# A change to a kernel

A Trainium2 kernel in raw Bass. Each change is traced through the code before it is run; then its result is given, and at the end why.

## The inputs

From the reference program:

~~~python
D_MODEL = 1024
BATCH = 1
SEQ = 512
DEPTH = 1
GRID_W = 64
CTX_LEN = 256
N_MIX_GROUPS = 4
D_GROUP = D_MODEL // N_MIX_GROUPS
D_MIX = N_MIX_GROUPS * D_GROUP
A_HEADS = 4
A_QK = 32
A_V = D_GROUP // A_HEADS
Q_BLOCK = 128
ROPE_BASE = 10000.0
B_HEADS = 4
B_DIM = D_GROUP // B_HEADS
WIN_R = 8
WIN_C = 16
POOL_SIZES = (2, 4, 8, 16)
POOL_CH = D_GROUP // len(POOL_SIZES)
HY_CH = D_GROUP
HY_ORDER = 2
HY_SHORT = 3
HY_BANDS = 16
HY_EMB = 1 + 2 * HY_BANDS
HY_HIDDEN = 64
HY_SIN_FREQ = 1.0
HY_MIN_DECAY = math.log(1e-2) / 1.5
HY_MAX_DECAY = math.log(1e-2) / 0.3
D_IN = 2 * A_HEADS * 2 * A_QK + A_HEADS * A_V + 3 * B_HEADS * B_DIM + D_GROUP + (HY_ORDER + 1) * HY_CH
N_EXPERTS = 16
N_EXPERT_GROUPS = 4
TOPK_GROUPS = 1
TOP_K = 2
D_EXPERT = 512
EPS = 1e-6
F32 = jnp.float32
ATTN_HEADS = 8
KV_HEADS = 2
Q_PER_KV = ATTN_HEADS // KV_HEADS
HEAD_DIM = 64
D_ATTN = ATTN_HEADS * HEAD_DIM
D_KV = KV_HEADS * HEAD_DIM
WINDOW = 128
BLOCK = 128
NUM_BUCKETS = 32
D_SSM = 512
def setup_inputs(seed=0):
    out = dict(first_inputs(seed))
    for name, value in second_inputs(seed + 1).items():
        if name != "x":
            out[name + "_2"] = value
    return out
def setup_inputs(seed=0):
    import zlib
    import numpy as np
    out = dict(_drawn_inputs(seed))
    spreads = {}
    factors = {'a_lambda': 8.0,
     'b_rpb': 8.0,
     'norm_gain_2': 8.0,
     'b_gate_2': 8.0,
     'attn_sink_2': 8.0,
     'rel_bias_table_2': 3.624,
     'ssm_a_re_2': 64.0,
     'ssm_a_im_2': 47.6,
     'ssm_log_dt_2': 49.744,
     'ssm_b_re_2': 64.0,
     'ssm_b_im_2': 64.0,
     'ssm_c_re_2': 64.0,
     'ssm_c_im_2': 64.0,
     'b_glu_2': 39.57}
    for name, (base, spread) in spreads.items():
        noise = np.random.default_rng([zlib.crc32(name.encode()), seed]).standard_normal(out[name].shape)
        drawn = base * np.exp(spread * noise) if base else spread * noise
        out[name] = jnp.asarray(drawn.astype(out[name].dtype))
    for name, factor in factors.items():
        out[name] = (out[name] * factor).astype(out[name].dtype)
    return out
~~~

## The kernel

This version passes the check below. Parts that the changes do not touch are left out, as marked.

~~~python
from contextlib import ExitStack
import math
import numpy as np
import concourse.bass as bass
from concourse import mybir
F32 = mybir.dt.float32
F32R = mybir.dt.float32r
ALU = mybir.AluOpType
ACT = mybir.ActivationFunctionType
AX_X = mybir.AxisListType.X
P = 128
D = 1024
KD = D // P
T = 512
C = 256
TC = T + C
QT = T // P
KT = TC // P
EPS = 1e-6
SLAB = 4096
RING = 3
# ... lines 22 to 36 left out
EXPERTS, EGROUPS, PER_GROUP = 16, 4, 4
DE = 512
PICKS = 2
OVER_MAX = (PICKS * T - 1) // P
# ... lines 41 to 75 left out
def turns(a, n):
    if a != "b":
        yield from [("s", 0, c) for c in range(2 if a == "a" else 1)]
    for i in range(n + 1):
        ahead, behind = i + 1 < n and not (a == "b" and i == 0), i >= 1
# ... lines 81 to 104 left out
        key = SECOND_CONV[turn[1]]
# ... lines 106 to 109 left out
def units_of_block_one():
# ... lines 111 to 124 left out
        u += [unit_of(a, turn) for turn in turns(a, QT * HEADS)]
        if a == "b":
            u += [((a, "ot", QT - 1), "act")]
# ... lines 128 to 134 stand in the diff
        self.at, self.released = {}, {}
        self.order = [k for k, _ in units]
        self.by = dict(units)
        assert len(self.by) == len(units)
        count = {"act": 0, "dve": 0}
        for n, (key, engine) in enumerate(units):
# ... lines 141 to 206 left out
def two_blocks(nc, xT_d, ctxT_d, slabs_d, vec_d, row_d, small_d, tab_d, bias_b_d, moe_d, g_bias_d, ssm_B_d,
               ssm_C_d, u_scr, y_scr, stream_rows, y_rows, prep_scr, gate_scr, zs_scr, out_d):
    U = Units(units_of_block_one() + units_after_moe())
    slab_at = {k: n for n, k in enumerate(SLABS)}
    with ExitStack() as ctx:
# ... lines 212 to 218 left out
        def sem(name):
            return ctx.enter_context(nc.semaphore(name))
        PS = ctx.enter_context(nc.psum_tensor("PS", [P, 2 * PSLOTS, 512], F32))
        xT = sb("xT", [P, KD, T])
        gsq, gain4, nst = sb("gsq", [P, KD, 2]), sb("gain4", [P, KD]), sb("nst", [P, 2, QT])
        hT = sb("hT", [P, KD, TC])
        ring = sb("ring", [P, RING, SLAB])
# ... lines 226 to 230 left out
        ada_sel = sb("ada_sel", [P, 2])
        gain1 = sb("gain1", [P, 8, 2])
        gain2 = sb("gain2", [P, 8])
        rstd = sb("rstd", [P, TC])
# ... lines 235 to 244 left out
        def region(start, shape):
            n = int(np.prod(shape))
            assert start + n <= arena.shape[1], (start, shape)
            names = "abcd"[:len(shape)]
            flat = arena[:, start:start + n]
            if len(shape) == 1:
                return flat
            return flat.rearrange(f"p ({' '.join(names)}) -> p {' '.join(names)}",
                                  **{c: s for c, s in zip(names, shape)})
# ... lines 254 to 298 left out
        ring_flat = ring[:].rearrange("p a b -> p (a b)")
# ... lines 300 to 306 left out
        ssm_p = rstd[:, 0:15 * 2 * GP].rearrange("p (a b) -> p a b", a=15)
# ... lines 308 to 319 left out
        gain_diag, shift_diag, shift_rows = region(4096, [KD, P]), region(5120, [KD, P]), region(6144, [D])
        rt_tab = region(26816, [P + 2 * EXPERTS + OVER_MAX + QT + P])
# ... lines 322 to 327 stand in the diff
        moe_hi = region(8192, [QT, D])
        taken = region(12288, [D])
# ... lines 330 to 335 left out
        y_tile = region(15872, [D])
# ... lines 337 to 411 left out
        def rounded(x):
            return bass.AP(twin[x.tensor.name], x.offset, x.ap)
        def as_float(x):
            return rounded(x).bitcast(F32)
        def split_weights(n):
            if n < N_GATE:
                half = gate_half(n // 2).rearrange("p (k c) -> p k c", k=KD)
# ... lines 419 to 456 left out
        s_act_read = sem("s_act_read")
# ... lines 458 to 492 left out
        s_mean = sem("s_mean")
# ... lines 494 to 498 left out
        s_o = sem("s_o")
        s_pool_d = sem("s_pool_d")
# ... lines 501 to 513 stand in the diff
        s_taken_tr = sem("s_taken_tr")
        s_taken_hi, s_taken_lo = sem("s_taken_hi"), sem("s_taken_lo")
        s_moe_hi = [sem(f"s_moe_hi{j}") for j in range(3)]
        s_moe_lo = [sem(f"s_moe_lo{j}") for j in range(3)]
# ... lines 518 to 563 left out
        s_moe_w = [sem(f"s_moe_w{j}") for j in range(3)]
# ... lines 565 to 572 left out
        def bank(key, half):
            return PS[:, 2 * U.slot(key) + half, :]
        def both(key):
            s = U.slot(key)
            return PS[:, 2 * s:2 * s + 2, :].rearrange("p a b -> p (a b)")
        def banks_free(eng, key):
            was = U.before(key)
            if was is not None:
                eng.wait_ge(s_act_read if U.by[was] == "act" else s_dve_read, U.released[was])
        def read(eng, key):
            eng.wait_ge(s_act_read if U.by[key] == "act" else s_dve_read, U.released[key])
# ... lines 584 to 597 left out
        def _(sp):
# ... lines 599 to 601 left out
            sp.dma_start(ada_sel[:], tab_d["ada_sel"]).then_inc(s_small, 16)
# ... lines 603 to 606 left out
            def load(n):
# ... lines 608 to 613 left out
                sp.dma_start(ring[:, slot, cols], slabs_d[n, :, cols]).then_inc(s_slab[slot], 16)
# ... lines 615 to 621 left out
            def load_late(key):
                n = slab_at[key]
                sp.dma_start(ring[:, SLOT_OF[n], :], slabs_d[n]).then_inc(s_slab[SLOT_OF[n]], 16)
# ... lines 625 to 631 left out
            sp.dma_start(xT[:], xT_d).then_inc(s_x, 16)
# ... lines 633 to 635 left out
            sp.dma_start(tie_t[:], tab_d["tie"]).then_inc(s_tie_in, 16)
# ... lines 637 to 650 left out
            def stack(to, of, parts):
                for h in range(2):
                    for c in range(2):
                        rows = slice(64 * h + 32 * c, 64 * h + 32 * c + 32)
                        for b in parts:
                            sp.dma_start(as_float(to[32 * b:32 * b + 32, 2 * h + c:2 * h + c + 5:4]),
                                         as_float(of[rows])).then_inc(s_stack, 16)
# ... lines 658 to 665 left out
            sp.dma_start(y_rows[P * EXPERTS:], tab_d["no_token"].broadcast_to([P * OVER_MAX, D])).then_inc(s_y_clear, 16)
# ... lines 667 to 685 left out
                sp.dma_start(y_back[q], y_scr[P * q:P * q + P].rearrange("p (a n) -> p a n", a=2)).then_inc(s_yback, 16)
            filled(sp, ("wo", 1))
            for n in range(2):
# ... lines 689 to 697 stand in the diff
                return sp.value_load(expert_i[0:1, bass.ds(j, 1)], min_val=0, max_val=EXPERTS - 1)
            def load_w1_w3(j):
                e = expert_of(j)
                sp.wait_ge(s_moe_lo[0], 2 * j)
                sp.dma_start(ring[:, 0], moe_d[bass.ds(3 * e, 1)].rearrange("a p c -> p (a c)")).then_inc(s_moe_w[0], 16)
                sp.wait_ge(s_moe_lo[1], 2 * j)
                sp.dma_start(ring[:, 1], moe_d[bass.ds(3 * e + 1, 1)].rearrange("a p c -> p (a c)")).then_inc(s_moe_w[1], 16)
            def load_w2(j):
# ... lines 706 to 712 stand in the diff
            last = expert_of(tiles - 1)
            sp.wait_ge(s_moe_lo[0], 2 * tiles)
            sp.dma_start(ring[:, 0], moe_d[bass.ds(3 * last + 2, 1)].rearrange("a p c -> p (a c)")).then_inc(s_moe_w[0], 16)
            sp.wait_ge(s_moe_lo[1], 2 * tiles)
            load(N_BEFORE_MOE)
            sp.wait_ge(s_moe_lo[2], 2 * tiles - 2)
            load(N_BEFORE_MOE + 1)
            sp.wait_ge(s_moe_lo[2], 2 * tiles)
            load(N_BEFORE_MOE + 2)
            sp.wait_ge(s_moe_y, tiles)
# ... lines 723 to 785 left out
        def _(pool):
# ... lines 787 to 805 left out
            for q in range(Q_SSM):
# ... lines 807 to 815 left out
                pool.dma_start(prep_at(q, "D"), prep_D.rearrange("p a b -> p (a b)")).then_inc(s_out_ed, 16)
            pool.wait_ge(s_qk_hi, 3)
            nc.gpsimd.tensor_tensor(rounded(q_lo_b), q_b.rearrange("p j (i c) -> p j i c", c=256), as_float(q_hi_b),
                                    ALU.subtract).then_inc(s_qk_lo, 1)
            pool.wait_ge(s_qk_hi, 4)
            nc.gpsimd.tensor_tensor(rounded(k_lo_b), k_b, as_float(k_hi_b), ALU.subtract).then_inc(s_qk_lo, 1)
# ... lines 822 to 826 left out
            for level, half in enumerate((1, 1, 2, 4)):
# ... lines 828 to 830 left out
                else:
                    a, b, lo, hi = src[:, :, lo:hi - 2 * half], src[:, :, lo + 2 * half:hi], lo + half, hi - half
# ... lines 833 to 842 left out
                pool.wait_ge(s_pool, n)
                nc.gpsimd.tensor_tensor(pool_d[rows, group, :], pool_d[rows, group, :],
# ... lines 845 to 853 stand in the diff
                pool.indirect_dma_start(out=taken, out_offset=None, in_=stream_rows,
                                        in_offset=bass.IndirectOffsetOnAxis(ap=at_, axis=0)).then_inc(s_taken, 16)
# ... lines 856 to 858 left out
            with pool.Fori(0, tiles) as j:
                pool.wait_ge(s_taken_tr, j + 1)
                pool.wait_ge(s_taken, 16 * j + 16)
                nc.gpsimd.tensor_copy(tile_i, tokens_i[:, bass.ds(j + 1, 1)]).then_inc(s_tile_i, 1)
# ... lines 863 to 865 left out
            pool.wait_ge(s_rows, 16 * tiles + 16 * QT)
            pool.sem_inc(s_pool_go, 1)
            pool.wait_ge(s_route, 2)
            for t in range(QT):
                for side, to in enumerate((moe_y, moe_hi)):
                    pool.indirect_dma_start(out=to[:, t], out_offset=None, in_=y_rows,
                                            in_offset=bass.IndirectOffsetOnAxis(ap=row_i[:, side, t:t + 1], axis=0)
# ... lines 873 to 878 left out
            def load_rotations(q):
                pool.dma_start(ssm_E.rearrange("p a b c -> p (a b c)"), prep_at(q, "E")).then_inc(s_ed, 16)
                pool.dma_start(ssm_D.rearrange("p a b -> p (a b)"), prep_at(q, "D")).then_inc(s_ed, 16)
# ... lines 882 to 912 left out
            for half in range(2):
                pool.wait_ge(s_ba, 4 * half + 4)
                gates_back(1, 4 * half)
        @block.scalar
        def _(act):
            steps = [0]
            def then(ins):
                steps[0] += 1
                ins.then_inc(s_act, 1)
                act.wait_ge(s_act, steps[0])
# ... lines 923 to 926 left out
            def ada_copy(j):
# ... lines 928 to 930 left out
                nc.scalar.activation(ada_row, bank(("ada", j), 0), ACT.Copy).then_inc(s_act_read, 1)
# ... lines 932 to 937 left out
            def root(job, x):
                act.wait_ge(s_mean, job)
                nc.scalar.activation(x, x, ACT.Sqrt).then_inc(s_root, 1)
# ... lines 941 to 945 left out
            def spectrum(f):
                filled(act, ("spec", f))
                nc.scalar.activation(spec[:, f].rearrange("p a b -> p (a b)"), both(("spec", f)),
                                     ACT.Copy).then_inc(s_act_read, 1)
# ... lines 950 to 952 left out
            for k in range(KD):
                if k % 4 == 0:
                    spectrum(k // 4)
                nc.scalar.activation(sq[:, k, 0:T], xT[:, k], ACT.Square).then_inc(s_sq, 1)
# ... lines 957 to 962 left out
            for k in range(KD):
                act.wait_ge(s_hmul, 2 * k + 2)
                nc.scalar.activation(hT[:, k, 0:T], hT[:, k, 0:T], ACT.Identity,
                                     bias=mod[:, k, 0:1]).then_inc(s_h, 1)
                nc.scalar.activation(hT[:, k, T:TC], hT[:, k, T:TC], ACT.Identity,
                                     bias=mod[:, k, 1:2]).then_inc(s_h, 1)
            def copy_unit(key, dst, src, scale=1.0):
                filled(act, key)
                nc.scalar.activation(dst, src, ACT.Copy, scale=scale).then_inc(s_act_read, 1)
# ... lines 972 to 977 left out
            nc.scalar.activation(ssm_p[:, 10], ssm_p[:, 0], ACT.Exp, scale=float(STEP)).then_inc(s_ssm_e, 1)
# ... lines 979 to 1003 left out
            for c in range(6):
                nc.scalar.activation(hy_u[:, c], hy_raw[:, c, 1:T + 1], ACT.Identity, bias=V("short_b", c, c + 1),
                                     scale=V("short_w", 6 + c, 7 + c)).then_inc(s_conv0, 1)
# ... lines 1007 to 1011 left out
            nc.scalar.activation(rounded(q_hi_a), q_a, ACT.Copy).then_inc(s_qk_hi, 1)
            act.wait_ge(s_conv, 6)
            copy_unit(("u_tr", 0), hy_tm.rearrange("p a b -> p (a b)"), both(("u_tr", 0)))
            nc.scalar.activation(rounded(k_hi_a), by_256(k_a), ACT.Copy).then_inc(s_qk_hi, 1)
            act.wait_ge(s_lam, 1)
            nc.scalar.activation(lam[:, 2:4], lam[:, 0:2], ACT.Exp).then_inc(s_lam_e, 1)
            def out_tr(a, qt):
# ... lines 1019 to 1021 left out
                nc.scalar.activation(mixT[:, first:first + 2, P * qt:P * qt + P],
                                     bank(key, 0)[:, 0:2 * P].rearrange("p (a b) -> p a b", a=2),
                                     ACT.Copy).then_inc(s_act_read, 1)
            def high_b(i):
                if i == 9:
                    act.wait_ge(s_stack, 16 * 32)
                    read(act, ("bk_ctx",))
                    nc.scalar.activation(rounded(q_hi_b), q_b.rearrange("p j (i c) -> p j i c", c=256),
                                         ACT.Copy).then_inc(s_qk_hi, 1)
                if i == 11:
                    filled(act, ("fwd", 1, QT - 1))
                    nc.scalar.activation(rounded(k_hi_b), k_b, ACT.Copy).then_inc(s_qk_hi, 1)
            n = QT * HEADS
            for a in ("a", "b"):
                base = 0 if a == "a" else 2 * n
                for turn in turns(a, n):
                    key, reader = unit_of(a, turn)
                    i = turn[-1]
                    if turn[0] == "s":
# ... lines 1041 to 1045 left out
                        nc.scalar.activation(prob_a[:, i % 2, c] if a == "a" else prob_b[i % 2], both(key)[:, 0:TC], ACT.Exp,
                                             bias=stat[:, j % 8, 0:1], scale=1.0,
                                             accum_out=stat[:, j % 8, 1:2]).then_inc(s_act_read, 1)
                    elif turn[0] == "s_b":
# ... lines 1050 to 1053 left out
                        nc.scalar.activation(prob_b[turn[1]], both(key)[:, 0:TC], ACT.Exp, bias=stat[:, j % 8, 0:1], scale=1.0,
                                             accum_out=stat[:, j % 8, 1:2]).then_inc(s_act_read, 1)
                    elif turn[0] == "t":
# ... lines 1057 to 1061 left out
                        nc.scalar.activation(probT_a if a == "a" else probT_b, both(key)[:, 0:TC], ACT.Copy).then_inc(s_act_read, 1)
                    elif turn[0] == "conv":
                        if key[0] == "u_tr":
                            copy_unit(key, hy_tm.rearrange("p a b -> p (a b)"), both(key))
# ... lines 1066 to 1068 left out
                    elif turn[0] == "ot_a":
                        filled(act, key)
                        nc.scalar.activation(mixT[:, 0:2], both(key).rearrange("p (a b) -> p a b", a=2),
                                             ACT.Copy).then_inc(s_act_read, 1)
                    elif turn[0] == "ot":
                        out_tr(a, i)
                if a == "a":
                    root(3, o_root[:])
# ... lines 1077 to 1080 left out
            for g in range(2):
                ins = nc.scalar.activation(mixT[:, 4 + g], bank(key, g), ACT.Copy, scale=V("pool_scale", g, g + 1))
            ins.then_inc(s_act_read, 1)
            act.wait_ge(s_rt_w, 2)
            for out, scale in ((shift_diag, mod[:, 24:32, 0]), (gain_diag, gain2[:])):
                for k in range(KD):
# ... lines 1087 to 1092 stand in the diff
                if again:
                    act.wait_ge((s_w1x, s_w3x, s_moe_y)[n], j)
                for c in range(2):
                    cols = slice(2048 * c, 2048 * c + 2048)
                    nc.scalar.activation(rounded(moe_w_hi[n][:, cols]), ring[:, n, cols], ACT.Copy).then_inc(s_moe_hi[n], 1)
            for k in range(KD):
                act.wait_ge(s_x1, k + 1)
                nc.scalar.activation(sq_2[:, k], xT[:, k], ACT.Square).then_inc(s_sq, 1)
# ... lines 1101 to 1108 stand in the diff
            for t in range(QT):
                copy_unit(("h_tr", t), h_rows[:, t], both(("h_tr", t)), rt_rstd[:, t:t + 1])
            act.wait_ge(s_route, 1)
            tiles = act.value_load(tiles_i[0:1, 0:1], min_val=0, max_val=OVER_MAX) + EXPERTS
            act.wait_ge(s_y_clear, 16)
            def moe_y_out(j, first=False):
# ... lines 1115 to 1119 left out
                nc.scalar.activation(y_tile, PS[:, 6:8, :].rearrange("p a b -> p (a b)"), ACT.Copy).then_inc(s_y_act, 1)
                act.wait_ge(s_y_act, j + 1)
                act.dma_start(y_rows[bass.ds(P * j, P), :], y_tile).then_inc(s_rows, 16)
            def gT_high(j):
                act.wait_ge(s_moe_gtr, j + 1)
                nc.scalar.activation(rounded(moe_gT_hi.rearrange("p a b -> p (a b)")), PS[:, 4, :],
                                     ACT.Copy).then_inc(s_moe_gT_hi, 1)
            def moe_tile(j, behind):
                act.wait_ge(s_taken_tr, j + 1)
                if behind >= 1:
# ... lines 1130 to 1136 stand in the diff
                if behind >= 1:
                    moe_high(1, j)
                act.wait_ge(s_w1x, j + 1)
# ... lines 1140 to 1145 stand in the diff
                        act.wait_ge(s_rows, 16 * QT)
                    moe_high(2, j - 1, behind >= 2)
            moe_tile(0, 0)
            moe_tile(1, 1)
            with act.Fori(2, tiles) as j:
                moe_tile(j, 2)
            act.wait_ge(s_moe_w[0], 16 * tiles + 16)
            act.wait_ge(s_w1x, tiles)
            for c in range(2):
                cols = slice(2048 * c, 2048 * c + 2048)
                nc.scalar.activation(rounded(moe_w_hi[0][:, cols]), ring[:, 0, cols], ACT.Copy).then_inc(s_moe_hi[2], 1)
            moe_y_out(tiles - 2)
            gT_high(tiles - 1)
            moe_y_out(tiles - 1)
            def in2_high(n):
# ... lines 1161 to 1165 left out
                nc.scalar.activation(rounded(in_hi[n % 3]), in2_weights(n), ACT.Copy).then_inc(s_in_hi, 1)
            for n in range(3):
                in2_high(n)
# ... lines 1169 to 1175 stand in the diff
            def in2_unit(key):
                if key[0] == "q":
                    copy_unit(key, q_g[:, 2 * key[1]:2 * key[1] + 2], two(key), B_SCALE)
                elif key[0] == "kv":
                    filled(act, key)
                    nc.scalar.activation(v_T, bank(key, 1), ACT.Copy)
                    nc.scalar.activation(k_g[:, 0], bank(key, 0), ACT.Copy)
                    nc.scalar.activation(k_g[0:64, 1], bank(key, 0)[64:128], ACT.Copy)
                    nc.scalar.activation(k_g[64:128, 1], bank(key, 0)[0:64], ACT.Copy).then_inc(s_act_read, 1)
                elif key[0] == "u":
                    copy_unit(key, u_T[:, 2 * key[1]:2 * key[1] + 2], two(key))
                    if key[1] == 0:
                        copy_unit(("v_tr",), v_g.rearrange("p a b -> p (a b)"), bank(("v_tr",), 0))
                else:
                    z = z_a if key[0] == "za" else z_s
                    filled(act, key)
                    nc.scalar.activation(z[:, 2 * key[1]:2 * key[1] + 2], two(key), ACT.Silu).then_inc(s_act_read, 1)
# ... lines 1193 to 1198 left out
            def high(n):
# ... lines 1200 to 1209 left out
                nc.scalar.activation(rounded(w_hi[:, n % 2, 0:w.shape[1]]), w, ACT.Copy).then_inc(s_w_hi, 1)
            def gate_raw(n):
# ... lines 1212 to 1215 left out
                nc.scalar.activation(gate_stage[:, c], bank(key, 0), ACT.Identity,
                                     bias=V("b_gate", KD * c + m, KD * c + m + 1)).then_inc(s_act_read, 1)
# ... lines 1218 to 1220 left out
            def z_high(c):
# ... lines 1222 to 1225 left out
                nc.scalar.activation(rounded(z_hi[c]), z_a[:, c], ACT.Copy).then_inc(s_z_hi, 1)
            def ssm_step(kind, q, j=None):
# ... lines 1228 to 1230 left out
                elif kind == "kern":
# ... lines 1232 to 1236 left out
                    ins.then_inc(s_act_read, 1)
                elif kind == "sv":
# ... lines 1239 to 1245 left out
                    ins.then_inc(s_act_read, 1)
                else:
# ... lines 1248 to 1253 left out
                    ins.then_inc(s_act_read, 1)
            unsaved = []
            for round_, turn in enumerate_rounds(n):
# ... lines 1257 to 1275 left out
                if turn[0] == "s":
# ... lines 1277 to 1281 left out
                    for c in range(2):
                        ins = nc.scalar.activation(g_prob[:, i % 2, c, 0:cols], bank(key, c)[:, 0:cols], ACT.Exp,
                                                   bias=st[:, c:c + 1], accum_out=st[:, 2 + c:3 + c])
                    ins.then_inc(s_act_read, 1)
                elif turn[0] == "t":
# ... lines 1287 to 1289 left out
                    nc.scalar.activation(g_probT[:, :, 0:cols], two(key, cols), ACT.Copy).then_inc(s_act_read, 1)
# ... lines 1291 to 1300 left out
            for j in range(2):
                key = ("glu", j)
                filled(act, key)
                for c in range(2):
                    ins = nc.scalar.activation(glu_s[:, 2 * j + c], bank(key, c), ACT.Sigmoid,
                                               bias=V("b_glu", 2 * j + c, 2 * j + c + 1))
                ins.then_inc(s_act_read, 1)
                high(N_GATE + j)
            for c in range(4):
                act.wait_ge(s_ssm_out, c + 1)
                nc.scalar.activation(rounded(u_hi[:, c]), u_y[:, c], ACT.Copy).then_inc(s_u_hi, 1)
# ... lines 1312 to 1318 left out
            def merged_high(m):
                act.wait_ge(s_merged, m + 1)
                nc.scalar.activation(rounded(merged_hi[:, m]), merged[:, m], ACT.Copy).then_inc(s_m_hi, 1)
# ... lines 1322 to 1328 left out
            for n in range(N_GATE + 10 + KD, N_SPLIT):
                high(n)
            for k in range(KD):
                act.wait_ge(s_x3, k + 1)
                nc.scalar.activation(sq2[:, k], xT[:, k], ACT.Square).then_inc(s_sq, 1)
            root(6, rstd[:, 0:T])
        @block.vector
        def _(dve):
            steps = [0]
            def then(ins):
                steps[0] += 1
                ins.then_inc(s_dve, 1)
                dve.wait_ge(s_dve, steps[0])
# ... lines 1342 to 1379 left out
            for t in range(QT):
# ... lines 1381 to 1383 left out
                nc.vector.tensor_tensor(even_odd[:, 1, t], filt[:, t, :, 0], filt[:, t, :, 1],
                                        ALU.subtract).then_inc(s_eo, 1)
# ... lines 1386 to 1393 left out
            nc.vector.tensor_scalar(fnorm[:], bank(key, 0)[:, 0:8:2], EPS, None, ALU.add).then_inc(s_dve_read, 1)
            read(dve, key)
            dve.sem_inc(s_mean, 1)
# ... lines 1397 to 1399 left out
            def norm(key, n):
# ... lines 1401 to 1404 left out
                dve.sem_inc(s_mean, 1)
            def inverse(job, x):
                dve.wait_ge(s_root, job)
                then(nc.vector.reciprocal(x, x))
# ... lines 1409 to 1412 left out
            for k in range(KD):
                nc.vector.scalar_tensor_tensor(out=hT[:, k, 0:T], in0=xT[:, k], scalar=gain1[:, k, 0:1],
                                               in1=rstd[:, 0:T], op0=ALU.mult, op1=ALU.mult).then_inc(s_hmul, 1)
                nc.vector.scalar_tensor_tensor(out=hT[:, k, T:TC], in0=hT[:, k, T:TC], scalar=gain1[:, k, 1:2],
                                               in1=rstd[:, T:TC], op0=ALU.mult, op1=ALU.mult).then_inc(s_hmul, 1)
# ... lines 1418 to 1625 left out
            def low_part(n, x, hi, lo):
                dve.wait_ge(s_qk_hi, n + 1)
                nc.vector.tensor_tensor(rounded(lo), x, as_float(hi), ALU.subtract).then_inc(s_qk_lo, 1)
# ... lines 1629 to 1675 left out
            def mean_a():
# ... lines 1677 to 1679 left out
                nc.vector.tensor_scalar(o_root[:], o_root[:], 1.0 / VD, EPS, ALU.mult, ALU.add).then_inc(s_mean, 1)
# ... lines 1681 to 1720 left out
            dve.wait_ge(s_router_in, 16)
            experts = [P, KD, EXPERTS]
# ... lines 1723 to 1728 stand in the diff
                                    ALU.mult).then_inc(s_rt_w, 1)
            def moe_low(n, j):
                for c in range(2):
                    cols = slice(2048 * c, 2048 * c + 2048)
                    dve.wait_ge(s_moe_hi[n], 2 * j + c + 1)
                    nc.vector.tensor_tensor(rounded(moe_w_lo[n][:, cols]), ring[:, n, cols], as_float(moe_w_hi[n][:, cols]),
                                            ALU.subtract).then_inc(s_moe_lo[n], 1)
            for j in range(4):
                key = ("wo", j)
                filled(dve, key)
                for c in range(2):
                    m = 2 * j + c
                    ins = nc.vector.scalar_tensor_tensor(out=xT[:, m], in0=bank(key, c), scalar=mod[:, 16 + m, 0:1],
                                                         in1=xT[:, m], op0=ALU.mult, op1=ALU.add)
                    if c:
                        ins.then_inc(s_dve_read, 1)
                        read(dve, key)
                        dve.sem_inc(s_x1, 1)
# ... lines 1747 to 1758 stand in the diff
                                    ALU.mult).then_inc(s_dve_read, 1)
            read(dve, ("rt",))
            then(nc.vector.tensor_tensor(rt_logit, rt_logit, rt_const[:, None, :].broadcast_to(by_expert), ALU.add))
# ... lines 1762 to 1767 stand in the diff
            then(nc.vector.tensor_tensor(rt_score, rt_score, rt_a[:, 0:QT, None].broadcast_to([P, QT, EXPERTS]), ALU.mult))
            then(nc.vector.tensor_tensor(rt_sel, rt_score, R("router_b")[:, None, :].broadcast_to([P, QT, EXPERTS]),
# ... lines 1770 to 1774 left out
            def rank(x, n, out):
# ... lines 1776 to 1786 left out
            rank(rt_a[:, 0:NG].rearrange("p (t g) -> p t g", t=QT), QT, rt_g.rearrange("p (t g) -> p t g", t=QT))
            then(nc.vector.tensor_scalar(rt_g, rt_g, 0.5, None, ALU.is_lt))
            rank(in_group, NG, rt_e)
# ... lines 1790 to 1856 left out
            key = ("list",)
# ... lines 1858 to 1861 left out
            moe_low(1, 0)
# ... lines 1863 to 1868 left out
            tiles = dve.value_load(tiles_i[0:1, 0:1], min_val=0, max_val=OVER_MAX) + EXPERTS
            def gT_low(j):
                dve.wait_ge(s_moe_gT_hi, j + 1)
                flat = "p a b -> p (a b)"
                nc.vector.tensor_tensor(rounded(moe_gT_lo.rearrange(flat)), PS[:, 4, :], as_float(moe_gT_hi.rearrange(flat)),
                                        ALU.subtract).then_inc(s_moe_gT_lo, 1)
            def moe_tile(j, behind):
                dve.wait_ge(s_taken_hi, j + 1)
# ... lines 1877 to 1884 stand in the diff
                dve.wait_ge(s_silu_m, j + 1)
                dve.wait_ge(s_w3x, j + 1)
                if behind >= 1:
                    dve.wait_ge(s_moe_gtr, j)
                nc.vector.tensor_tensor(moe_g, moe_s, PS[:, 1, :], ALU.mult).then_inc(s_moe_g, 1)
            nc.vector.memset(gsq[:, :, 0:1], 1.0).then_inc(s_gsq, 1)
# ... lines 1891 to 1898 stand in the diff
                nc.vector.tensor_tensor(rounded(moe_w_lo[0][:, cols]), ring[:, 0, cols], as_float(moe_w_hi[0][:, cols]),
                                        ALU.subtract).then_inc(s_moe_lo[2], 1)
            gT_low(tiles - 1)
            def in2_low(n):
# ... lines 1903 to 1906 left out
                nc.vector.tensor_tensor(rounded(w), w, as_float(in_hi[n % 3]), ALU.subtract).then_inc(s_in_lo, 1)
# ... lines 1908 to 1914 left out
            for j in range(4):
                key = ("y_tr", j)
                filled(dve, key)
                for c in range(2):
                    k = 2 * j + c
                    ins = nc.vector.scalar_tensor_tensor(out=xT[:, k], in0=bank(key, c), scalar=mod[:, 40 + k, 0:1],
                                                         in1=xT[:, k], op0=ALU.mult, op1=ALU.add)
# ... lines 1922 to 1927 left out
            for half in range(2):
                key, tiles_of = ("n3", half), slice(2 * half, 2 * half + 2)
                filled(dve, key)
                sums = PS[:, 2 * U.slot(key):2 * U.slot(key) + 2, 0:2]
                then(nc.vector.tensor_scalar(nst[:, 1, tiles_of], sums[:, :, 0], 1.0 / D, EPS, ALU.mult, ALU.add))
                nc.vector.scalar_tensor_tensor(out=nst[:, 0, tiles_of], in0=nst[:, 1, tiles_of], scalar=EPS * D,
# ... lines 1934 to 1940 stand in the diff
            dve.wait_ge(s_gsq, 3)
            filled(dve, ("n4",))
            for k in range(KD):
                ins = nc.vector.scalar_tensor_tensor(out=hT[:, k, 0:T], in0=xT[:, k], scalar=gain4[:, k:k + 1],
# ... lines 1945 to 1951 left out
            def normed_x():
                filled(dve, ("nx",))
                for k in range(KD):
                    ins = nc.vector.scalar_tensor_tensor(out=xT[:, k], in0=xT[:, k], scalar=V("final_g", k, k + 1),
# ... lines 1956 to 1960 left out
            for k in range(KD):
                dve.wait_ge(s_h_hi, k + 1)
                nc.vector.tensor_tensor(rounded(hT[:, k, 0:T]), hT[:, k, 0:T], as_float(h_hi[:, k]),
                                        ALU.subtract).then_inc(s_h_lo, 1)
# ... lines 1965 to 2060 left out
            def low(n):
                w = split_weights(n)
                dve.wait_ge(s_w_hi, n + 1)
                nc.vector.tensor_tensor(rounded(w), w, as_float(w_hi[:, n % 2, 0:w.shape[1]]), ALU.subtract).then_inc(s_w_lo, 1)
            def z_low(c):
                dve.wait_ge(s_z_hi, c + 1)
                nc.vector.tensor_tensor(rounded(z_a[:, c]), z_a[:, c], as_float(z_hi[c]), ALU.subtract).then_inc(s_z_lo, 1)
# ... lines 2068 to 2122 left out
            for c in range(4):
                dve.wait_ge(s_u_hi, c + 1)
                nc.vector.tensor_tensor(rounded(u_y[:, c]), u_y[:, c], as_float(u_hi[:, c]), ALU.subtract).then_inc(s_u_lo, 1)
# ... lines 2126 to 2132 left out
            def merged_low(m):
                dve.wait_ge(s_m_hi, m + 1)
                nc.vector.tensor_tensor(rounded(merged[:, m]), merged[:, m], as_float(merged_hi[:, m]), ALU.subtract).then_inc(s_m_lo, 1)
# ... lines 2136 to 2155 left out
            for j in range(4):
# ... lines 2157 to 2161 left out
                for c in range(2):
                    k = 2 * j + c
                    ins = nc.vector.tensor_tensor(xT[:, k], bank(key, c), xT[:, k], ALU.add)
                    if c:
                        ins.then_inc(s_dve_read, 1)
                        read(dve, key)
                        dve.sem_inc(s_x3, 1)
                    else:
                        ins.then_inc(s_x3, 1)
            norm(("n5",), T)
            inverse(6, rstd[:, 0:T])
            for k in range(KD):
                nc.vector.scalar_tensor_tensor(out=hT[:, k, 0:T], in0=xT[:, k], scalar=V("final_gain", k, k + 1),
                                               in1=rstd[:, 0:T], op0=ALU.mult, op1=ALU.mult).then_inc(s_final, 1)
        @block.tensor
        def _(pe):
            def start_unit(key):
# ... lines 2179 to 2188 left out
            def ada(j):
# ... lines 2190 to 2195 left out
                for half in range(2):
# ... lines 2197 to 2278 left out
            def tokens(name, w, col, parts=range(2)):
                for j in parts:
                    key = (name, j)
                    start_unit(key)
                    tiles = range(4 * j, min(4 * j + 4, KT))
# ... lines 2284 to 2352 left out
            def inverse(o, c):
                key = ("inv", o, c)
                start_unit(key)
                pe.wait_ge(s_spec, QT * (o + 1))
                products(bank(key, 0), [(hy_Y[:, f, cs, P * c:P * c + P], inv[:, cs, f])
                                        for cs in range(2) for f in range(QT)], last=True)
# ... lines 2359 to 2451 left out
            def route_sums(ks):
                for k in ks:
                    for n, (done, w, x) in enumerate(((s_x1, rt_w[:, k], xT[:, k]), (s_sq, ones[:, 0:32], sq_2[:, k]))):
                        pe.wait_ge(done, (2 * KD if n else 0) + k + 1)
                        ins = nc.tensor.matmul(bank(("rs",), 0)[32 * n:32 * n + 32, :], w, x, start=(k == 0), stop=(k == KD - 1))
                    if k == 0:
                        ins.then_inc(s_filled, 1)
                if k == KD - 1:
                    ins.then_inc(s_route_sums, 1)
# ... lines 2461 to 2469 stand in the diff
            start_unit(key)
            pe.wait_ge(s_diags, 1)
            flat = shift_diag.rearrange("p a b -> p (a b)")
            for half in range(2):
                products(bank(key, half), [(ones[:], flat[:, 512 * half:512 * half + 512])], last=(half == 1))
            key = ("rc",)
            start_unit(key)
            pe.wait_ge(s_rt_w, 2)
            products(bank(key, 0)[:, 0:EXPERTS], [(ones[:], rt_shift[:, k]) for k in range(KD)], last=True)
            w_out(1)
            start_unit(("rs",))
# ... lines 2481 to 2483 left out
            w_out(3)
            route_sums((4, 5, 6, 7))
# ... lines 2486 to 2496 stand in the diff
            pe.wait_ge(s_picked, 1)
            pe.wait_ge(s_route_in, 16)
            blocks = pick_pad.rearrange("p a b -> p (a b)")
# ... lines 2500 to 2505 stand in the diff
            products(bank(key, 0)[:, 0:LIST], [(hot_slot[:, n], hot_tile[:, n]) for n in range(PICKS * QT)], last=True)
            read(pe, key)
            read(pe, ("h_tr", QT - 1))
            pe.wait_ge(s_route, 1)
            tiles = pe.value_load(tiles_i[0:1, 0:1], min_val=0, max_val=OVER_MAX) + EXPERTS
# ... lines 2511 to 2523 left out
            def expert_in(n, j, w, w_hi_):
                for k in range(KD):
                    if k % 4 == 0:
                        pe.wait_ge(s_moe_lo[n], 2 * j + k // 4 + 1)
# ... lines 2528 to 2534 left out
            def expert_out(j, behind, w2=w2, w2_hi=w2_hi):
# ... lines 2536 to 2538 left out
                for k in range(DE // P):
                    if k % 2 == 0:
                        pe.wait_ge(s_moe_lo[2], 2 * j + k // 2 + 1)
# ... lines 2542 to 2546 left out
            def moe_tile(j, behind):
                pe.wait_ge(s_taken_lo, j + 1)
                if behind >= 1:
                    pe.wait_ge(s_silu_m, j)
                expert_in(0, j, w1, w1_hi).then_inc(s_w1x, 1)
                if behind >= 1:
                    transpose_g(j - 1)
                pe.wait_ge(s_taken, 16 * j + 32)
                transpose_taken()
                if behind >= 1:
                    pe.wait_ge(s_moe_g, j)
                expert_in(1, j, w3, w3_hi).then_inc(s_w3x, 1)
                if behind >= 1:
                    expert_out(j - 1, behind >= 2)
            pe.wait_ge(s_taken, 16)
# ... lines 2562 to 2569 left out
            pe.wait_ge(s_y_act, tiles)
# ... lines 2571 to 2789 left out
def shape_tables():
# ... lines 2791 to 2822 left out
    ada_sel = (p[:, None] % 32 == np.arange(2)).astype(np.float64)
# ... lines 2824 to 2880 left out
def rows_of(a):
    parts = {"lambda": a["a_lambda"], "subln": a["a_subln_g"], "router_b": a["router_b"], "sink": a["attn_sink_2"],
             "f_b3": a["hy_f_b3"]}
    flat = np.concatenate([parts[k].reshape(-1) for k in ROW])
    return np.broadcast_to(flat, (P, NROW)).copy()
# ... lines 2886 to 2890 left out
    key = np.arange(GRID_W)
# ... lines 2892 to 2943 left out
~~~

## The check

Each version is built for the chip and then run in the instruction-level simulator with its race detector on. The run must end, and the outputs must be finite and agree with the reference within bounds. A version can fail by a data race, a semaphore race, a deadlock, NaN or inf, wrong values, a read of memory that it has not written, or a refusal by the build. The simulator fills memory that was never written with NaN and refuses most reads of bytes that still belong to an earlier tile.

## Change 1, to the kernel above

~~~diff
--- before.py
+++ after.py
@@ -128,7 +128,7 @@
     u += [(("pm",), "act")]
     u += [(("wo", 0), "dve"), (("sr",), "act"), (("rc",), "act"), (("wo", 1), "dve")]
     u += [(("rs",), "act"), (("wo", 2), "dve"), (("wo", 3), "dve"), (("rt",), "dve")]
-    u += [(("h_tr", t), "act") for t in range(QT)] + [(("rank",), "dve"), (("list",), "dve")]
+    u += [(("h_tr", t), "act") for t in range(QT - 1)] + [(("rank",), "dve"), (("h_tr", QT - 1), "act"), (("list",), "dve")]
     return u
 class Units:
     def __init__(self, units):
@@ -322,6 +322,7 @@
         rt_sums, rt_w, rt_shift = region(27115, [T]), region(27627, [KD, 32]), region(27883, [KD, EXPERTS])
         rt_logit, rt_const, rt_rstd = region(28011, [QT, EXPERTS]), region(28075, [EXPERTS]), region(28091, [QT])
         sq_2 = region(R_HY, [KD, T])
+        shift_hi_lo, root_hi_lo, eps_t = region(5120, [D]), region(22096, [T]), region(28095, [1])
         hot_tile, hot_slot = region(14848, [PICKS * QT, LIST]), region(15872, [PICKS * QT, P])
         h_rows = region(0, [QT, D])
         moe_y = region(0, [QT, D])
@@ -501,13 +502,14 @@
         s_x1 = sem("s_x1")
         s_tie_in = sem("s_tie_in")
         s_exp_r = sem("s_exp_r")
-        s_rt_w, s_diags, s_rstd_r, s_logit, s_h_rows, s_route_sums = (sem(x) for x in ("s_rt_w", "s_diags", "s_rstd_r", "s_logit", "s_h_rows", "s_route_sums"))
+        s_rt_w, s_diags, s_rstd_r, s_logit, s_rt_x, s_route_sums = (sem(x) for x in ("s_rt_w", "s_diags", "s_rstd_r", "s_logit", "s_rt_x", "s_route_sums"))
         s_route_in = sem("s_route_in")
         s_y_clear = sem("s_y_clear")
         s_pool_go = sem("s_pool_go")
         s_picked = sem("s_picked")
         s_route = sem("s_route")
         s_hot = sem("s_hot")
+        s_shift, s_root_lo = sem("s_shift"), sem("s_root_lo")
         s_list = sem("s_list")
         s_tile_i = sem("s_tile_i")
         s_taken = sem("s_taken")
@@ -689,9 +691,8 @@
                 sp.dma_start(ring[:, n], moe_d[n]).then_inc(s_moe_w[n], 16)
             sp.dma_start(rt_tab, tab_d["route"]).then_inc(s_route_in, 16)
             for t in range(QT):
-                sp.wait_ge(s_h_rows, t + 1)
+                read(sp, ("h_tr", t))
                 sp.dma_start(stream_rows[P * t:P * t + P], h_rows[:, t]).then_inc(s_rows, 16)
-            sp.dma_start(ring[:, 2], moe_d[2]).then_inc(s_moe_w[2], 16)
             sp.wait_ge(s_route, 1)
             tiles = sp.value_load(tiles_i[0:1, 0:1], min_val=0, max_val=OVER_MAX) + EXPERTS
             def expert_of(j):
@@ -706,7 +707,12 @@
                 e = expert_of(j)
                 sp.wait_ge(s_moe_lo[2], 2 * j)
                 sp.dma_start(ring[:, 2], moe_d[bass.ds(3 * e + 2, 1)].rearrange("a p c -> p (a c)")).then_inc(s_moe_w[2], 16)
-            load_w1_w3(1)
+            sp.wait_ge(s_taken, 16)
+            e_1 = expert_of(1)
+            sp.dma_start(ring[:, 0], moe_d[bass.ds(3 * e_1, 1)].rearrange("a p c -> p (a c)")).then_inc(s_moe_w[0], 16)
+            sp.dma_start(ring[:, 2], moe_d[2]).then_inc(s_moe_w[2], 16)
+            sp.wait_ge(s_moe_lo[1], 2)
+            sp.dma_start(ring[:, 1], moe_d[bass.ds(3 * e_1 + 1, 1)].rearrange("a p c -> p (a c)")).then_inc(s_moe_w[1], 16)
             with sp.Fori(2, tiles) as j:
                 load_w1_w3(j)
                 load_w2(j - 1)
@@ -845,9 +851,6 @@
                                         pool_u[rows, group, POOL_PAD:POOL_PAD + T], ALU.subtract).then_inc(s_pool_d, 1)
                 pool.wait_ge(s_pool_d, level + 1)
                 src = dst
-            for t in range(QT):
-                read(pool, ("h_tr", t))
-                nc.gpsimd.tensor_tensor(h_rows[:, t], h_rows[:, t], shift_rows, ALU.add).then_inc(s_h_rows, 1)
             pool.wait_ge(s_route, 1)
             tiles = pool.value_load(tiles_i[0:1, 0:1], min_val=0, max_val=OVER_MAX) + EXPERTS
             def take(at_):
@@ -1087,6 +1090,8 @@
                     ins = nc.scalar.activation(out[:, k], ident[:], ACT.Copy, scale=scale[:, k:k + 1])
                 ins.then_inc(s_diags, 1)
             copy_unit(("sr",), shift_rows, both(("sr",)))
+            read(act, ("sr",))
+            nc.scalar.activation(rounded(shift_hi_lo), shift_rows, ACT.Copy, scale=ada_sel[:, 0:1]).then_inc(s_shift, 1)
             copy_unit(("rc",), rt_const, bank(("rc",), 0)[:, 0:EXPERTS])
             def moe_high(n, j, again=True):
                 act.wait_ge(s_moe_w[n], 16 * j + 16)
@@ -1101,8 +1106,11 @@
                 if k in (3, 5):
                     moe_high((k - 3) // 2, 0, False)
             act.wait_ge(s_route_sums, 1)
-            copy_unit(("rs",), rt_sums[0:64], bank(("rs",), 0)[0:64])
-            root(4, rt_rstd)
+            nc.scalar.activation(rt_sums[32:64], bank(("rs",), 0)[32:64], ACT.Sqrt, scale=1.0 / D,
+                                 bias=eps_t[32:64]).then_inc(s_act_read, 1)
+            read(act, ("rs",))
+            for n in range(2):
+                nc.scalar.activation(rounded(root_hi_lo[32 * n:32 * n + 32]), rt_sums[32:64], ACT.Copy).then_inc(s_shift, 1)
             act.wait_ge(s_logit, 1)
             nc.scalar.activation(rt_score, rt_score, ACT.Exp).then_inc(s_exp_r, 1)
             act.wait_ge(s_rstd_r, 1)
@@ -1130,7 +1138,7 @@
                     act.wait_ge(s_w3x, j)
                 nc.scalar.activation(rounded(taken_hi.rearrange("p a b -> p (a b)")),
                                      PS[:, 2:4, :].rearrange("p a b -> p (a b)"), ACT.Copy).then_inc(s_taken_hi, 1)
-                if behind >= 1:
+                if behind >= 2:
                     moe_high(0, j)
                 if behind >= 2:
                     moe_y_out(j - 2)
@@ -1140,6 +1148,8 @@
                 if behind >= 1:
                     act.wait_ge(s_moe_g, j)
                 nc.scalar.activation(moe_s, PS[:, 0, :], ACT.Silu).then_inc(s_silu_m, 1)
+                if behind == 0:
+                    moe_high(0, j + 1)
                 if behind >= 1:
                     gT_high(j - 1)
                     if behind == 1:
@@ -1169,7 +1179,7 @@
             for k in range(KD):
                 act.wait_ge(s_x2, k + 1)
                 nc.scalar.activation(sq[:, k, 0:T], xT[:, k], ACT.Square).then_inc(s_sq, 1)
-            root(5, nst[:])
+            root(4, nst[:])
             for k in range(KD):
                 act.wait_ge(s_h2, k + 1)
                 nc.scalar.activation(rounded(h_hi[:, k]), hT[:, k, 0:T], ACT.Copy).then_inc(s_h_hi, 1)
@@ -1723,6 +1733,7 @@
             dve.wait_ge(s_pool_d, 4)
             then(nc.vector.memset(rt_w, 0.0))
             then(nc.vector.memset(pick_pad, 0.0))
+            then(nc.vector.memset(eps_t, EPS))
             nc.vector.tensor_tensor(rt_w[:, :, 0:EXPERTS], router_w[:], gain2[:, :, None].broadcast_to(experts),
                                     ALU.mult).then_inc(s_rt_w, 1)
             nc.vector.tensor_tensor(rt_shift, router_w[:], mod[:, 24:32, 0:1].broadcast_to(experts),
@@ -1747,12 +1758,16 @@
                     else:
                         ins.then_inc(s_x1, 1)
                 if j == 2:
+                    dve.wait_ge(s_shift, 1)
+                    nc.vector.tensor_tensor(rounded(shift_hi_lo[32:33]), shift_rows[32:33], as_float(shift_hi_lo[32:33]),
+                                            ALU.subtract).then_inc(s_root_lo, 1)
                     moe_low(0, 0)
+            dve.wait_ge(s_route_sums, 1)
+            nc.vector.tensor_copy(rt_sums[0:32], bank(("rs",), 0)[0:32]).then_inc(s_rt_x, 1)
+            dve.wait_ge(s_tie_in, 16)
             filled(dve, ("rt",))
             sums = bank(("rt",), 0)[:, 0:64 * QT].rearrange("p (t c) -> p t c", c=64)
-            nc.vector.tensor_scalar(rt_rstd, sums[:, :, 32], 1.0 / D, EPS, ALU.mult, ALU.add).then_inc(s_mean, 1)
-            dve.wait_ge(s_tie_in, 16)
-            inverse(4, rt_rstd)
+            then(nc.vector.reciprocal(rt_rstd, sums[:, :, 32]))
             dve.sem_inc(s_rstd_r, 1)
             by_expert = [P, QT, EXPERTS]
             nc.vector.tensor_tensor(rt_logit, sums[:, :, 0:EXPERTS], rt_rstd[:, :, None].broadcast_to(by_expert),
@@ -1762,6 +1777,9 @@
             then(nc.vector.tensor_reduce(rt_a[:, 0:QT], rt_logit, AX_X, ALU.max))
             nc.vector.tensor_tensor(rt_score, rt_logit, rt_a[:, 0:QT, None].broadcast_to(by_expert),
                                     ALU.subtract).then_inc(s_logit, 1)
+            dve.wait_ge(s_shift, 3)
+            nc.vector.tensor_tensor(rounded(root_hi_lo[64:96]), rt_sums[32:64], as_float(root_hi_lo[32:64]),
+                                    ALU.subtract).then_inc(s_root_lo, 1)
             dve.wait_ge(s_exp_r, 1)
             then(nc.vector.tensor_reduce(rt_a[:, 0:QT], rt_score, AX_X, ALU.add))
             then(nc.vector.reciprocal(rt_a[:, 0:QT], rt_a[:, 0:QT]))
@@ -1877,8 +1895,11 @@
                 flat = "p a b -> p (a b)"
                 nc.vector.tensor_tensor(rounded(taken_lo.rearrange(flat)), PS[:, 2:4, :].rearrange(flat),
                                         as_float(taken_hi.rearrange(flat)), ALU.subtract).then_inc(s_taken_lo, 1)
+                if behind == 0:
+                    moe_low(0, j + 1)
+                if behind >= 2:
+                    moe_low(0, j)
                 if behind >= 1:
-                    moe_low(0, j)
                     moe_low(1, j)
                     gT_low(j - 1)
                     moe_low(2, j - 1)
@@ -1891,8 +1912,9 @@
             nc.vector.tensor_tensor(gsq[:, :, 1], V("final_g"), V("final_g"), ALU.mult).then_inc(s_gsq, 1)
             nc.vector.tensor_tensor(gain4[:], V("final_g"), V("norm_gain"), ALU.mult).then_inc(s_gsq, 1)
             moe_tile(0, 0)
-            with dve.Fori(1, tiles) as j:
-                moe_tile(j, 1)
+            moe_tile(1, 1)
+            with dve.Fori(2, tiles) as j:
+                moe_tile(j, 2)
             for c in range(2):
                 cols = slice(2048 * c, 2048 * c + 2048)
                 dve.wait_ge(s_moe_hi[2], 2 * (tiles - 1) + c + 1)
@@ -1934,7 +1956,7 @@
                                                in1=sums[:, :, 1], op0=ALU.mult, op1=ALU.add).then_inc(s_dve_read, 1)
                 read(dve, key)
             nc.vector.tensor_scalar(nst[:, 0], nst[:, 0], 1.0 / D, None, ALU.mult).then_inc(s_mean, 1)
-            inverse(5, nst[:])
+            inverse(4, nst[:])
             for n in range(2):
                 nc.vector.tensor_tensor(diag[:, n], ident[:, None, :].broadcast_to([P, QT, P]),
                                         nst[:, n, :, None].broadcast_to([P, QT, P]), ALU.mult).then_inc(s_diag, 1)
@@ -2461,9 +2483,12 @@
             def rows_of(t):
                 key = ("h_tr", t)
                 start_unit(key)
-                for k in range(KD):
-                    ins = nc.tensor.matmul(both(key)[:, P * k:P * k + P], xT[:, k, P * t:P * t + P], gain_diag[:, k],
-                                           start=True, stop=True)
+                for half in range(2):
+                    nc.tensor.matmul(bank(key, half), rounded(root_hi_lo[0:96, P * t:P * t + P]),
+                                     rounded(shift_hi_lo[0:96, 512 * half:512 * half + 512]), start=True, stop=False)
+                    for k in range(4 * half, 4 * half + 4):
+                        ins = nc.tensor.matmul(both(key)[:, P * k:P * k + P], xT[:, k, P * t:P * t + P], gain_diag[:, k],
+                                               start=False, stop=(k % 4 == 3))
                 ins.then_inc(s_filled, 1)
             w_out(0)
             key = ("sr",)
@@ -2486,11 +2511,13 @@
             key = ("rt",)
             start_unit(key)
             read(pe, ("rs",))
+            pe.wait_ge(s_rt_x, 1)
             for t in range(QT):
                 ins = nc.tensor.transpose(bank(key, 0)[:, 64 * t:64 * t + 64], rt_sums[0:64, P * t:P * t + P], ident[0:64, 0:64])
             ins.then_inc(s_filled, 1)
             pe.wait_ge(s_diags, 2)
-            for t in range(QT):
+            pe.wait_ge(s_root_lo, 2)
+            for t in range(QT - 1):
                 rows_of(t)
             key = ("rank",)
             start_unit(key)
@@ -2500,6 +2527,7 @@
             window_at = lambda b: blocks[:, EXPERTS * b:EXPERTS * (b + QT + 1)]
             products(bank(key, 0)[:, 0:(QT + 1) * EXPERTS],
                      [(rt_tab[:, 0:P], window_at(QT))] + [(ones[:], window_at(b)) for b in reversed(range(QT))], last=True)
+            rows_of(QT - 1)
             key = ("list",)
             start_unit(key)
             pe.wait_ge(s_hot, 1)
~~~

### Trace

1. Hunks in order.
   - Units list: `("rank",)` moves before `("h_tr", 3)`.
   - Regions: adds `shift_hi_lo` at 5120..6144, `root_hi_lo` at 22096..22608 and `eps_t` at 28095.
   - Semaphores: `s_h_rows` goes. `s_rt_x`, `s_shift` and `s_root_lo` arrive.
   - SP: waits on `h_tr` reads directly. The `ring[:, 2]` load moves. The expert 1 loads are written out behind `s_taken`.
   - Pool: the shift addition is removed.
   - ACT: writes `shift_hi_lo`. A square root from PSUM replaces the `rs` copy and `root(4, rt_rstd)`. `moe_high(0, 1)` moves into tile 0. `root(5, nst[:])` becomes `root(4, nst[:])`.
   - DVE: `eps_t` memset, two low parts, copy of `rs` rows 0:32, reciprocal of column 32, `moe_low(0, 1)` in tile 0, tile 1 unrolled, `inverse(5)` becomes `inverse(4)`.
   - PE: a 96-row matmul opens each `h_tr` bank, with new waits, and `rows_of(3)` comes after `rank`.

2. Unit order. PE now issues h_tr 0, 1, 2, rank, h_tr 3, list, which is the list's order, so `s_filled` counts agree. ACT copies h_tr 0 to 3 in order, and DVE takes rank then list. Could this wait in a circle? Rank needs `s_picked` from DVE, and the printed DVE path to it needs only ACT's exponential, issued before the h_tr copies. h_tr 3 then follows rank on PE. No cycle.

3. `shift_hi_lo` lies on `shift_diag`. Does PE still read that region? ACT writes it after `copy_unit(("sr",))`, whose `filled` wait covers the last `sr` matmul, and `read(act, ("sr",))` covers `shift_rows`. `ada_sel` is 1 where p % 32 == 0, so rows 0, 32, 64 and 96 hold shift_hi. DVE rewrites row 32 with shift_lo after `s_shift` 1. All of 0:96 is written.

4. `root_hi_lo`: ACT writes rows 0:32 and 32:64 (`s_shift` 2, 3). DVE writes 64:96 after `dve.wait_ge(s_shift, 3)`. Both DVE inputs start at partition 32, so the quadrants match. The product is root_hi·shift_hi + root_hi·shift_lo + root_lo·shift_hi. Scaling by 1/root leaves the shift, which is the value Pool used to add. PE waits `s_root_lo` 2, which follows both DVE writes and through them ACT's three. Whether unseen lines use 22096..22608 in that window cannot be told.

5. `eps_t` is [128, 1], memset before `s_rt_w`; ACT passes `act.wait_ge(s_rt_w, 2)` long before the square root. It begins where `rt_rstd` (28091..28095) ends. The arena's size is left out.

6. `rs` bank: ACT reads rows 32:64 while DVE may read rows 0:32, both after `s_route_sums`. Is this a bank conflict? The Trainium skill's PSUM page says different 32-partition quadrants of one bank may be accessed together, and measured that as clean. The slot's next user comes after PE's `pe.wait_ge(s_rt_x, 1)`, which covers the DVE read that `s_act_read` does not. The transpose then sees all of 0:64 written.

7. h_tr accumulation: `start=True` over 512 columns of one bank sets the bits there. Four 128-column matmuls with `start=False` add onto them. Each half uses its own bank, so neither clears the other. The DVE reciprocal of `sums[:, :, 32]` is 1/root, as `rt_rstd` must be.

8. SP: `ring[:, 0]` for expert 1 is loaded after `s_taken` 16 instead of `s_moe_lo[0]` 2. Are ring readers done? `s_taken` 16 follows Pool's `s_route` wait. SP waits on `s_route` itself, and DVE posts routing only after `moe_low(0, 0)` in its FIFO queue, which itself waited for ACT's `s_moe_hi[0]`. That is covered. Pool's next gather needs `s_taken` 16 and `s_taken_tr` 1, so two gathers do not mix under the wait. `ring[:, 2]` is loaded later than before. `ring[:, 1]` keeps `s_moe_lo[1]` 2.

9. Tile 0: ACT does the SiLU after `s_w1x` 1, then `moe_high(0, 1)` waits `s_moe_w[0]` 32 and `s_w1x` 1, both reachable. DVE `moe_low(0, 1)` waits `s_moe_hi[0]` 3 and 4. ACT's SiLU needs PE, which needs `s_taken_lo` 1, posted just before. Tile 1: ACT and DVE both skip matrix 0; PE finds `s_moe_lo[0]` 3 and 4. Tile 2: SP waits 4, loads, `s_moe_w[0]` reaches 48, and ACT wants 16·2+16 = 48. Last: the total is 16·tiles+16 after the final load, as ACT asks. The MoE counts close.

10. Removed `rt` root job. The old line `nc.vector.tensor_scalar(rt_rstd, ...).then_inc(s_mean, 1)` was job 4, with `root(4, rt_rstd)` and `inverse(4, rt_rstd)`. All three are gone, so `s_mean` and `s_root` each lose one increment. The `nst` pair is renumbered 5 to 4. Is the later job renumbered too?

11. The later job is printed and untouched: DVE `norm(("n5",), T)` then `inverse(6, rstd[:, 0:T])`, and ACT `root(6, rstd[:, 0:T])`. By hand: job 3 is `o_root`, so `s_mean` is 3 after `mean_a`. `nst` makes it 4, matching `root(4, nst[:])`. `norm(("n5",))` executes one `dve.sem_inc(s_mean, 1)`, making 5. ACT runs `act.wait_ge(s_mean, job)` with job 6, and 5 < 6.

12. Could a hidden increment supply the missing one? The old jobs ran 4, 5, 6 with one increment each, so old `s_mean` was 5 after `nst` and 6 after `n5`; no whole job fits between. The diff adds no `s_mean` or `s_root` increment: its new semaphores are `s_shift`, `s_root_lo` and `s_rt_x`. An extra unseen increment would have let the old `root(6)` start before its sums were ready. On the other side, `s_root` stands at 4 after `nst`, while DVE's `inverse(6)` waits for 6. Even a completed root would bring only 5.

13. Consequence: ACT stops at `s_mean` 6 and DVE at `s_root` 6. `s_final` is never posted, so the final output cannot be finished. This holds on every schedule.

14. Weighing: the new PSUM, ring and f32r accesses close on printed lines, with unseen arena neighbours as the remaining doubt. The stale job number 6 is certain and comes at the end of the kernel. The forecast is a hang in the final normalisation.

Verdict before the run: it deadlocks (chance of passing: 3 in 100).

### Result

The version deadlocked.

~~~text
DeadlockException: Deadlock detected!
simulate(): machine quiescent with 15 timeline(s) still parked — deadlock:
  The program has branches, so an instruction said to be still to come may never run.
  Core 0: ACT is stuck at I-1967 (Activation, kernel.py:943): s_mean (Sem139) is 5 and must be >= 6. Everything found on this core that adds to it has run; DVE I-4348
~~~

## Trying a fix

Steps 10 to 13 found this fault. The message's s_mean is 5 where ACT must see 6: that is root(6, rstd[:, 0:T]), fed by norm(("n5",), T). The last job is now the fifth, so both root(6, ...) and inverse(6, ...) must name 5.

~~~diff
--- before.py
+++ after.py
@@ -1342,5 +1342,5 @@
                 act.wait_ge(s_x3, k + 1)
                 nc.scalar.activation(sq2[:, k], xT[:, k], ACT.Square).then_inc(s_sq, 1)
-            root(6, rstd[:, 0:T])
+            root(5, rstd[:, 0:T])
         @block.vector
         def _(dve):
@@ -2192,5 +2192,5 @@
                         ins.then_inc(s_x3, 1)
             norm(("n5",), T)
-            inverse(6, rstd[:, 0:T])
+            inverse(5, rstd[:, 0:T])
             for k in range(KD):
                 nc.vector.scalar_tensor_tensor(out=hT[:, k, 0:T], in0=xT[:, k], scalar=V("final_gain", k, k + 1),
~~~

With job 5, ACT's wait is met by the fifth s_mean increment, and its square root brings s_root to 5, which DVE then awaits. The counts stay exact, so neither wait passes early. The run had already reached the final normalisation, so most orderings of the change held. What remains is a comparison of values, chiefly the routing and the split shift product, and a race in the last few instructions. Chance of passing: 88 in 100.

The patched version passed the check.

The run confirms that the fifth `s_mean` increment now releases the final square root and that the values agree within the bounds; the patched version was not run on a chip. The patch cures the fault: both waits name the count that exists, with no added order, and no overlap or part of the change is given up. No printed line offers a better place to mend it.

## Why change 1 failed

The rule comes from the code: `root` and `inverse` wait for an absolute count equal to the job number, so each number has to equal the increments made up to that job. Before the change, the `s_mean` and `s_root` increments of the `rt_rstd` job kept the final norm's number right. A chip would hang as well, because no instruction raises `s_mean` to 6 (not run).

The trace in hindsight. Steps 10 to 12 decided it: they listed the removed increment, found the untouched job number and showed that no hidden increment could fill the gap. Step 2 is false in "needs only ACT's exponential": the printed DVE path before the rank also waits for `s_route_sums`, `s_tie_in` and `s_shift` 3. ACT issues the two writes that bring `s_shift` to 3 before that exponential, so there is still no circle. Step 8 rested on left-out lines for where `s_route` is posted. The pass of the patched version settles for the simulator the doubts of steps 4 and 5 about arena neighbours and size, and shows no race in step 6; it settles nothing about the chip.

To carry over. When a change removes one job from a sequence that waits on absolute counts of a shared semaphore, renumber every later job on both engines and recount the increments up to the last wait.
